# A change to a kernel

A Trainium2 kernel in raw Bass. Each change is traced through the code before it is run; then its result is given, and at the end why.

## The inputs

From the reference program:

~~~python
D_MODEL = 1024
BATCH = 1
SEQ = 512
DEPTH = 1
CHUNK = 64
N_META = 16
LEAD_PAD = 112
QBLOCK = 128
MIX_WIDTH = D_MODEL
RET_HEADS = 4
RET_DIM = MIX_WIDTH // 2 // RET_HEADS
DSA_HEADS = 8
DSA_OUT_DIM = MIX_WIDTH // 2 // DSA_HEADS
DSA_KV_DIM = 128
DSA_QK_DIM = DSA_KV_DIM
IDX_HEADS = 8
IDX_DIM = 64
DSA_TOPK_MAX = 256
ROPE_THETA = 10000.0
PEER_HEADS = 8
PEER_NKEYS = 128
PEER_N_EXPERTS = PEER_NKEYS * PEER_NKEYS
PEER_KEY_DIM = 256
PEER_TOPK = 16
PEER_BLOCK = 128
EPS = 1e-6
NEG = -1e30
SPLIT_SIZES = (RET_HEADS * RET_DIM,) * 4 + (DSA_HEADS * DSA_QK_DIM, DSA_KV_DIM, DSA_KV_DIM,
                                            IDX_HEADS * IDX_DIM, IDX_DIM, IDX_HEADS)
IN_WIDTH = sum(SPLIT_SIZES)
kernel_name = "hybrid_retention_dsa_peer_meta"
_drawn_inputs = setup_inputs
def setup_inputs(seed: int = 0) -> dict:
    key = jax.random.key(seed)
    ks = jax.random.split(key, 12)
    f32 = jnp.float32
    x = jax.random.normal(ks[0], (BATCH, SEQ, D_MODEL), f32)
    meta_tokens = jax.random.normal(ks[1], (N_META, D_MODEL), f32)
    norm_mix = 1.0 + 0.02 * jax.random.normal(ks[2], (DEPTH, D_MODEL), f32)
    w_in = jax.random.normal(ks[3], (DEPTH, D_MODEL, IN_WIDTH), f32) * D_MODEL ** -0.5
    w_uv = jax.random.normal(ks[4], (DEPTH, DSA_HEADS, DSA_KV_DIM, DSA_OUT_DIM), f32) * DSA_KV_DIM ** -0.5
    w_out = jax.random.normal(ks[5], (DEPTH, MIX_WIDTH, D_MODEL), f32) * MIX_WIDTH ** -0.5
    norm_ffn = 1.0 + 0.02 * jax.random.normal(ks[6], (DEPTH, D_MODEL), f32)
    peer_wq = jax.random.normal(ks[7], (DEPTH, D_MODEL, PEER_HEADS, PEER_KEY_DIM), f32) * D_MODEL ** -0.5
    peer_subkeys = jax.random.normal(ks[8], (DEPTH, PEER_HEADS, 2, PEER_NKEYS, PEER_KEY_DIM // 2), f32) * (PEER_KEY_DIM // 2) ** -0.5
    peer_u = jax.random.normal(ks[9], (DEPTH, PEER_N_EXPERTS, D_MODEL), f32) * D_MODEL ** -0.5
    peer_v = jax.random.normal(ks[10], (DEPTH, PEER_N_EXPERTS, D_MODEL), f32) * PEER_HEADS ** -0.5
    norm_final = 1.0 + 0.02 * jax.random.normal(ks[11], (D_MODEL,), f32)
    return {"x": x, "meta_tokens": meta_tokens, "norm_mix": norm_mix, "w_in": w_in,
            "w_uv": w_uv, "w_out": w_out, "norm_ffn": norm_ffn, "peer_wq": peer_wq,
            "peer_subkeys": peer_subkeys, "peer_u": peer_u, "peer_v": peer_v,
            "norm_final": norm_final}
def setup_inputs(seed=0):
    import zlib
    import numpy as np
    out = dict(_drawn_inputs(seed))
    spreads = {}
    factors = {}
    for name, (base, spread) in spreads.items():
        noise = np.random.default_rng([zlib.crc32(name.encode()), seed]).standard_normal(out[name].shape)
        drawn = base * np.exp(spread * noise) if base else spread * noise
        out[name] = __import__('jax').numpy.asarray(drawn.astype(out[name].dtype))
    for name, factor in factors.items():
        out[name] = (out[name] * factor).astype(out[name].dtype)
    return out
~~~

## The kernel

This version passes the check below. Parts that the changes do not touch are left out, as marked.

~~~python
from contextlib import ExitStack
import numpy as np
import concourse.bass as bass
from concourse import mybir
P = 128
D = 1024
KT = D // P
META = 16
FRAMES = 512
NB = FRAMES // P
ROWS = META + FRAMES
CHUNK = 64
RET_HEADS, RET_DIM = 4, 128
DSA_HEADS, DSA_DIM, DSA_OUT = 8, 128, 64
IDX_HEADS, IDX_DIM = 8, 64
# ... lines 16 to 18 left out
EPS = 1e-6
# ... lines 20 to 32 left out
CHUNKS = [
    ("iq", [(IQ, 512)], False),
    ("misc", [(DK, 256), (IK, IDX_DIM + IDX_HEADS)], True),
    ("dq0", [(DQ, 512)], False),
    ("dq1", [(DQ + 512, 512)], False),
    ("rk", [(RK, 512)], True),
    ("rv", [(RV, 512)], True),
    ("rq", [(RQ, 512)], False),
# ... lines 41 to 47 stand in the diff
ROUTE_TILES = 24
DENSE_BLOCKS = NB - 1
DENSE = DENSE_BLOCKS * P
SLOTS = PEER_HEADS * PEER_TOPK
ZERO_ROWS = 4
WQ_RING = 3
ZERO_STORES = P // ZERO_ROWS
def tables():
    f = np.float32
    pos = np.concatenate([np.arange(META, ROWS), np.arange(META)]).astype(f)
    out = {}
    for name, d in (("rope128", RET_DIM), ("rope64", IDX_DIM)):
# ... lines 60 to 70 left out
    seen = (m // CHUNK) <= (n // CHUNK)
# ... lines 72 to 79 left out
    out["iota"] = np.tile(np.arange(P, dtype=f), (P, 1))
    return out
def program(nc, io):
    with ExitStack() as ctx:
        in_phase, lasting = [], []
        def sem(name):
            in_phase.append(nc.alloc_semaphore(name))
            return in_phase[-1]
# ... lines 88 to 94 left out
        def sb(name, shape, dt=F32, c=None, side=None):
            return (c or ctx).enter_context(nc.sbuf_tensor(name, shape, dt, side=side))
        def sb_high(name, shape, dt=F32, c=None):
            return sb(name, shape, dt, c, "right")
        ident = sb("ident", [P, P])
        iota = sb("iota", [P, P])
        psum = ctx.enter_context(nc.psum_tensor("psum", [P, 8, 512], F32))
        gates_d = nc.dram_tensor("gate_map", (NKEYS, P, DENSE), F32, kind="Internal").ap()
        acts_d = nc.dram_tensor("up_acts", (NKEYS, P, DENSE), F32, kind="Internal").ap()
        acts_s = nc.dram_tensor("up_acts_sparse", (NKEYS, P, P), F32, kind="Internal").ap()
        g_row_d = nc.dram_tensor("g_ffn_row_d", (1, D), F32, kind="Internal").ap()
        base = dict(nc=nc, io=io, sem=sem, sb=sb, psum=psum, ident=ident, iota=iota, gates_d=gates_d, acts_d=acts_d, acts_s=acts_s)
        with ExitStack() as rows_ctx:
            mixed = sb("mixed", [P, NB, D], c=rows_ctx)
# ... lines 109 to 112 left out
            ret = dict(
                rq_t=sb_high("rq_t", [P, RET_HEADS, FRAMES], c=high),
                rk_t=sb_high("rk_t", [P, RET_HEADS, ROWS], c=high),
                rv=sb_high("rv", [P, NB + 1, 512], c=high),
            )
            st = dict(
                dq_t=sb("dq_t", [P, DSA_HEADS, FRAMES], c=stream),
                dk_t=sb("dk_t", [P, ROWS], c=stream),
                dv=sb("dv", [P, NB + 1, DSA_DIM], c=stream),
                bias=sb("sel_bias", [P, NB, ROWS], c=stream),
                gate=sb("gate", [P, NB, 512], c=stream),
            )
            st.update(rq_t=ret["rq_t"], rk_t=ret["rk_t"], rv=ret["rv"])
            with ExitStack() as c2:
                hi = sb("h_hi", [P, KT, ROWS], F32R, c=c2)
# ... lines 128 to 135 stand in the diff
            ret["decay_m"] = sb_high("decay_m", [META, RET_HEADS, FRAMES], c=high)
            ret["ret_scores"] = sb_high("ret_scores", [P, 2, NB + 1, FRAMES], c=high)
            heads = NB * DSA_HEADS
            ab = dict(
                sums=sb("ret_sums", [P, RET_HEADS, FRAMES], c=stream),
                stats=sb("ret_stats", [P, RET_HEADS, NB, 6], c=stream),
                moments=sb("ret_moments", [P, RET_HEADS, NB, 2], c=stream),
                rstd=sb("ret_rstd", [P, RET_HEADS, NB], c=stream),
                var=sb("ret_var", [P, RET_HEADS, NB], c=stream),
                ret_step=sb("ret_step", [P, RET_HEADS, NB], c=stream),
                masked=sb("att_masked", [P, 3, ROWS], c=stream),
                probs=sb("att_probs", [P, 3, ROWS], c=stream),
# ... lines 148 to 163 left out
                step=sb("ffn_step", [P, NB], c=stream),
            )
            ss = sb("ss_ffn", [P, NB, 2], c=stream)
# ... lines 167 to 173 left out
            with ExitStack() as c:
# ... lines 175 to 180 left out
                with ExitStack() as c3:
                    wq = TileStream(c3, "wq", lasting_sem, sb, psum, (0, 1), WQ_RING, WQ_RING)
                    mix_rows(ab, st, ret, mixed, x_hi, x_lo, ws_out, ss, wq, ut, g_row_d=g_row_d, **base)
                    with ExitStack() as c4:
                        route(c4, x_hi, x_lo, places, expert, gates, zeroed, wq, ut, **base)
                high.close()
                g_final = sb_high("g_final", [P, D], c=c)
                g_final_in = lasting_sem("g_final_in")
                with ExitStack() as c2:
# ... lines 190 to 336 stand in the diff
def three_pass(nc, out, l_hi, l_lo, r_hi, r_lo, first, last):
    nc.tensor.matmul(out, l_hi, r_hi, start=first, stop=False)
    nc.tensor.matmul(out, l_hi, r_lo, start=False, stop=False)
    return nc.tensor.matmul(out, l_lo, r_hi, start=False, stop=last)
class WeightStream:
    def __init__(self, c, name, sem, sb, ring=WRING):
        self.ring = ring
        self.raw = sb("raw_" + name, [P, RAWRING, 512], c=c)
        self.hi = sb("whi_" + name, [P, ring, 512], F32R, c=c)
        self.lo = sb("wlo_" + name, [P, ring, 512], F32R, c=c)
        self.loaded = [sem(f"w_loaded_{name}{i}") for i in range(RAWRING)]
        self.hi_done = sem("w_hi_" + name)
        self.lo_done = sem("w_lo_" + name)
        self.used = sem("w_used_" + name)
def load_unit(sp, ws, u, pieces):
    if u >= RAWRING:
        sp.wait_ge(ws.lo_done, u - RAWRING + 1)
    at = 0
    for src in pieces:
        w = src.shape[1]
        sp.dma_start(ws.raw[:, u % RAWRING, at:at + w], src).then_inc(ws.loaded[u % RAWRING], 16)
        at += w
def split_hi(nc, act, ws, u, loads, w):
    act.wait_ge(ws.loaded[u % RAWRING], 16 * loads)
    if u >= ws.ring:
        act.wait_ge(ws.used, u - ws.ring + 1)
    nc.scalar.activation(ws.hi[:, u % ws.ring, 0:w], ws.raw[:, u % RAWRING, 0:w], ACT.Copy).then_inc(ws.hi_done, 1)
def split_lo(eng_ops, eng, ws, u, w):
    eng.wait_ge(ws.hi_done, u + 1)
    eng_ops.tensor_tensor(ws.lo[:, u % ws.ring, 0:w], ws.raw[:, u % RAWRING, 0:w],
                            ws.hi[:, u % ws.ring, 0:w].bitcast(F32), ALU.subtract).then_inc(ws.lo_done, 1)
def loads_by_unit(counts):
    seen, out = [0] * RAWRING, []
    for u, n in enumerate(counts):
        seen[u % RAWRING] += n
        out.append(seen[u % RAWRING])
    return out
IN_UNITS = [(ci, k) for ci in range(len(CHUNKS)) for k in range(KT)]
IN_SEEN = loads_by_unit([len(CHUNKS[ci][1]) for ci, _ in IN_UNITS])
def in_unit(io, u):
    ci, k = IN_UNITS[u]
    return [io["w_in"][k * P:(k + 1) * P, c0:c0 + w] for c0, w in CHUNKS[ci][1]]
def key_width(b):
    return META + (b + 1) * P
def pieces(b):
    w = key_width(b)
# ... lines 383 to 389 stand in the diff
    relu = sb("idx_relu", [P, 4, PIECE], c=c)
    top8 = sb("idx_top8", [P, 8], c=c)
# ... lines 392 to 397 stand in the diff
    idx_added = sem("idx_added")
    masked_off = sem("idx_masked_off")
    top_done = sem("idx_top_done")
    replaced = sem("idx_replaced")
    bias_done = sem("idx_bias_done")
    tables_in = sem("rope_in")
    first_decay_in = sem("first_decay_in")
    proj_done = sem("proj_done")
# ... lines 406 to 409 left out
    copied = sem("plain_copied")
    outs = []
    for ci, (name, _, meta) in enumerate(CHUNKS):
# ... lines 413 to 416 left out
    nrot = {i: n for n, i in enumerate(rotated)}
    nplain = {i: n for n, i in enumerate(plain)}
    units, seen = IN_UNITS, IN_SEEN
# ... lines 420 to 440 left out
    def rows(b):
        return META if b == NB else P
    def wait_output(eng, i):
        ci = outs[i][0]
        if i == last_out[ci]:
            eng.wait_ge(ws.used, (ci + 1) * KT)
        else:
            eng.wait_ge(proj_done, i - ci + 1)
    def rope_parts(name, b):
        if name == "misc":
            return [(0, 1, 128, rope128, 0), (256, 1, 64, rope64, 128)]
        if name == "iq":
            return [(0, 8, 64, rope64, 0)]
        return [(0, 4, 128, rope128, 0)]
# ... lines 455 to 467 stand in the diff
                n = nrot[i]
                _, name, b = outs[i]
                r = rows(b)
                pe.wait_ge(rot_done, n + 1)
                if n >= 2:
                    pe.wait_ge(turned_copied, n - 1)
                tiles = 2 if name == "misc" else 4
                for t in range(tiles):
                    last = nc.tensor.transpose(psum[:, 4 + n % 2, t * P:t * P + r], rot[0:r, n % 2, t * P:(t + 1) * P],
                                               ident[0:r, 0:r])
                last.then_inc(rot_turned, 1)
            def index_scores(j):
                b, h, x = items[j]
                w = pieces(b)[1]
                if j == 0:
                    pe.wait_ge(turned_copied, nrot[first_item - 4] + 1)
                if j >= 2:
                    pe.wait_ge(relu_done, j - 1)
# ... lines 486 to 494 stand in the diff
                        pe.wait_ge(cos_done, nrot[j] + 1)
                    if j in nplain:
                        pe.wait_ge(copied, nplain[j] + 1)
                w = widths[ci]
                col = 0 if b == NB else META + b * P
                for k in range(KT):
                    u = ci * KT + k
                    if b == 0:
                        pe.wait_ge(ws.lo_done, u + 1)
                    s = u % ws.ring
                    last = three_pass(nc, psum[:, i % 4, 0:w], hi[:, k, col:col + P], lo[:, k, col:col + P],
                                      ws.hi[:, s, 0:w], ws.lo[:, s, 0:w], k == 0, k == KT - 1)
                    if i == last_out[ci]:
# ... lines 508 to 515 stand in the diff
                if i in nrot:
                    turn(i)
        def dve_rotate(dve, i):
            n = nrot[i]
            _, name, b = outs[i]
            r, bank = rows(b), psum[:, i % 4, :]
# ... lines 522 to 524 left out
            for src, heads, w, table, dst in rope_parts(name, b):
# ... lines 526 to 529 left out
                if heads == 1:
# ... lines 531 to 533 left out
                    last = nc.vector.tensor_tensor(tss[:, 0, 1], x[:, 0, 0], table[0:r, b, 2], ALU.mult)
                else:
                    cos = table[0:r, b, 0].unsqueeze(1).unsqueeze(1).broadcast_to([r, heads, 2, half])
                    nc.vector.tensor_tensor(tc, x, cos, ALU.mult)
                    for t in range(2):
                        sin = table[0:r, b, 1 + t].unsqueeze(1).broadcast_to([r, heads, half])
                        last = nc.vector.tensor_tensor(tss[:, :, t], x[:, :, 1 - t], sin, ALU.mult)
            last.then_inc(cos_done, 1)
        def dve_add(dve, j):
# ... lines 543 to 546 left out
            if j == 0:
                dve.wait_ge(copied, nplain[first_item - 4] + 1)
            if h == 0:
                nc.vector.tensor_scalar(r, relu[:, j % 4, 0:w], iw[:, b, 0:1], None, ALU.mult).then_inc(idx_added, 1)
            else:
                dve.wait_ge(idx_added, j - pieces(b)[0] + 1)
                nc.vector.scalar_tensor_tensor(out=r, in0=relu[:, j % 4, 0:w], scalar=iw[:, b, h:h + 1],
                                               in1=r, op0=ALU.mult, op1=ALU.add).then_inc(idx_added, 1)
        def dve_round(dve, q, t):
# ... lines 556 to 567 left out
            dve.wait_ge(replaced, n)
            if t == ROUNDS - 1:
                nc.vector.tensor_scalar(r, r, TAKEN, NEG, ALU.not_equal, ALU.mult).then_inc(bias_done, 1)
                dve.wait_ge(bias_done, q + 1)
                nc.vector.memset(unseen, NEG).then_inc(masked_off, 1)
# ... lines 573 to 584 stand in the diff
                    dve_round(dve, q, t)
                for j in items_at(i)[2:]:
                    dve_add(dve, j)
# ... lines 588 to 597 stand in the diff
                if i not in nrot:
                    continue
                n = nrot[i]
                r = rows(b)
                pool.wait_ge(cos_done, n + 1)
                if n >= 2:
                    pool.wait_ge(rot_turned, n - 1)
                if name == "misc":
                    nc.gpsimd.tensor_tensor(rot[0:r, n % 2, 0:192], t_cos[0:r, n % 2, 0:192], t_sin[0:r, n % 2, 0:192], ALU.add)
                    nc.gpsimd.tensor_tensor(rot[0:r, n % 2, 192:256], t_cos[0:r, n % 2, 128:192],
                                            t_sin[0:r, n % 2, 128:192], ALU.add).then_inc(rot_done, 1)
                else:
                    nc.gpsimd.tensor_tensor(rot[0:r, n % 2, :], t_cos[0:r, n % 2, :], t_sin[0:r, n % 2, :],
                                            ALU.add).then_inc(rot_done, 1)
        @block.scalar
        def _(act):
            def copy_turned(i):
                n = nrot[i]
                _, name, b = outs[i]
                act.wait_ge(rot_turned, n + 1)
                bank = psum[:, 4 + n % 2, :]
                r = rows(b)
                col = META + b * P if b < NB else 0
                if name == "misc":
                    nc.scalar.activation(st["dk_t"][:, col:col + r], bank[:, 0:r], ACT.Copy)
                    nc.scalar.activation(ik_t[:, col:col + r], bank[:, P:P + r], ACT.Copy).then_inc(turned_copied, 1)
                    return
                v = bank.rearrange("p (h n) -> p h n", n=P)[:, :, 0:r]
                if name == "rk":
                    dst = st["rk_t"][:, :, col:col + r]
                else:
                    tile, h0 = {"iq": (iq_t, 0), "dq0": (st["dq_t"], 0), "dq1": (st["dq_t"], 4), "rq": (st["rq_t"], 0)}[name]
                    dst = tile[:, h0:h0 + 4, b * P:(b + 1) * P]
                nc.scalar.activation(dst, v, ACT.Copy).then_inc(turned_copied, 1)
            def copy_plain(i):
                _, name, b = outs[i]
                wait_output(act, i)
# ... lines 635 to 667 stand in the diff
                if i in nrot:
                    copy_turned(i)
def refine_rstd(nc, dve, refined, n, rstd, var, step):
    at = 5 * n
    nc.vector.reciprocal(rstd, rstd).then_inc(refined, 1)
    dve.wait_ge(refined, at + 1)
    nc.vector.tensor_tensor(step, rstd, rstd, ALU.mult).then_inc(refined, 1)
    dve.wait_ge(refined, at + 2)
    nc.vector.tensor_tensor(step, step, var, ALU.mult).then_inc(refined, 1)
    dve.wait_ge(refined, at + 3)
    nc.vector.tensor_scalar(step, step, -0.5, 1.5, ALU.mult, ALU.add).then_inc(refined, 1)
    dve.wait_ge(refined, at + 4)
    nc.vector.tensor_tensor(rstd, rstd, step, ALU.mult).then_inc(refined, 1)
    dve.wait_ge(refined, at + 5)
def mix_rows(ab, st, ret, mixed, x_hi, x_lo, ws, ss, wq, ut, nc, io, sem, sb, psum, ident, g_row_d, **_):
    decay, decay_m, ret_scores = ret["decay"], ret["decay_m"], ret["ret_scores"]
    rq_t, rk_t, rv = ret["rq_t"], ret["rk_t"], ret["rv"]
    sums, stats, moments, rstd, var = ab["sums"], ab["stats"], ab["moments"], ab["rstd"], ab["var"]
# ... lines 686 to 691 left out
    xn = [raw_rows[:, 0], raw_rows[:, 1]] + [x[:].rearrange("p r n -> p (r n)")[:, 0:D] for x in (masked, probs)]
    tables_in = [sem(f"decay_in{h}") for h in range(RET_HEADS)]
    meta_in = sem("decay_meta_in")
    uv_in = sem("uv_in")
    g_turned = sem("g_row_turned")
    g_in = sem("g_row_in")
# ... lines 698 to 704 left out
    root = sem("ret_root")
    refined = sem("rstd_refined")
# ... lines 707 to 721 left out
    meta_turned = sem("meta_probs_turned")
# ... lines 723 to 735 left out
    squared = sem("out_squared")
    summed_up = sem("ffn_summed_up")
    mean_done = sem("ffn_mean")
    ffn_root = sem("ffn_root")
    scaled = sem("ffn_scaled")
# ... lines 741 to 744 left out
    LAST = NB - 1
    UNITS = NB * DSA_HEADS
    STEPS = UNITS + 4
    scale = float(DSA_DIM ** -0.5)
    HALF = KT // 2
    T_BANK, NORM_BANKS = 5, (2, 4, 6, 7, 5)
    seen = loads_by_unit([1] * (2 * KT))
# ... lines 752 to 770 left out
    def cols(p):
# ... lines 772 to 777 left out
    with nc.Block() as block:
        @block.sync
        def _(sp):
# ... lines 781 to 783 left out
            def load_rows(p):
                b = ORDER[p]
                sp.wait_ge(m_turned, 2 * p + 2)
                sp.dma_start(mixed[:, b], io["x"][b * P:(b + 1) * P, :]).then_inc(x_in[b], 16)
            sp.dma_start(decay_m[:], io["decay_meta"]).then_inc(meta_in, 16)
# ... lines 789 to 796 left out
            sp.dma_start(g_row[:], g_row_d[0:1, :].broadcast_to([P, D])).then_inc(g_in, 16)
# ... lines 798 to 811 left out
        def _(pool):
            nc.gpsimd.memset(ret_scores[:, :, 0, :], 0.0).then_inc(padded, 1)
            for i in range(UNITS):
                p, h = divmod(i, DSA_HEADS)
                pool.wait_ge(exp_done, i + 1)
                if h == 0 and p >= 2:
                    pool.wait_ge(meta_turned, p - 1)
                nc.gpsimd.tensor_copy(meta_probs[:, p % 2, h * META:(h + 1) * META],
                                      probs[:, i % 3, 0:META]).then_inc(meta_gathered, 1)
# ... lines 821 to 848 left out
                    last = nc.tensor.matmul(psum[:, 2 * (i % 2) + x, 0:w], st["dq_t"][:, h, b * P:(b + 1) * P],
                                            st["dk_t"][:, x * w:(x + 1) * w], start=True, stop=True)
# ... lines 851 to 866 left out
                    last = nc.tensor.matmul(psum[:, 6, 0:P], st["dv"][:, j + 1], probs_t[:, i % 2, j, :],
                                            start=(j == 0), stop=(j == b))
                last.then_inc(valued, 1)
            def turn_dv_meta():
                nc.tensor.transpose(psum[:, T_BANK, 0:META], st["dv"][0:META, 0], ident[0:META, 0:META]).then_inc(dv_meta_turned, 1)
# ... lines 872 to 1001 left out
        def _(dve):
            def decays(h):
                table, table_m = mixed[:, LAST, 0:FRAMES], mixed[0:META, LAST, FRAMES:2 * FRAMES]
                if h:
                    dve.wait_ge(tables_in[h], 16)
                    dve.wait_ge(meta_in, 16)
                    table, table_m = decay[:, h], decay_m[:, h]
# ... lines 1009 to 1039 left out
                nc.vector.tensor_tensor(mixed[:, :, hcols], mixed[:, :, hcols], st["gate"][:, :, hcols],
                                        ALU.mult).then_inc(gated, 1)
# ... lines 1042 to 1102 left out
            def scale_rows(p):
                if p == 0:
                    dve.wait_ge(g_in, 16)
                nc.vector.scalar_tensor_tensor(out=xn[p], in0=mixed[:, ORDER[p]], scalar=rstd_f[:, p:p + 1], in1=g_row[:],
                                               op0=ALU.mult, op1=ALU.mult).then_inc(scaled, 1)
# ... lines 1108 to 1183 left out
        def _(act):
# ... lines 1185 to 1188 left out
            def square(p, half):
                act.wait_ge(added, 2 * p + half + 1)
                nc.scalar.activation(xn[p][:, half * 512:half * 512 + 512], mixed[:, ORDER[p], half * 512:half * 512 + 512], ACT.Square,
                                     accum_out=ss[:, p, half:half + 1]).then_inc(squared, 1)
# ... lines 1193 to 1208 left out
            def exponentials(i):
# ... lines 1210 to 1214 left out
                nc.scalar.activation(probs[:, i % 3, 0:w], masked[:, i % 3, 0:w], ACT.Exp, bias=shift[:, i:i + 1],
                                     scale=scale, accum_out=total[:, i:i + 1]).then_inc(exp_done, 1)
# ... lines 1217 to 1271 left out
class TileStream:
# ... lines 1273 to 1276 left out
        self.hi = sb("ts_hi_" + name, [P, slots, KT, P], F32R, c=c)
        self.lo = sb("ts_lo_" + name, [P, slots, KT, P], F32R, c=c)
        self.bank = [psum[:, b, :] for b in banks]
        self.loaded = [sem(f"ts_loaded_{name}{i}") for i in range(raws)]
        self.hi_done = sem("ts_hi_" + name)
        self.lo_done = sem("ts_lo_" + name)
# ... lines 1283 to 1288 left out
    def split_hi(self, nc, act, n):
        act.wait_ge(self.loaded[n % self.raws], 16 * (n // self.raws + 1))
        if n >= self.slots:
            act.wait_ge(self.product_done, n - self.slots + 1)
        nc.scalar.activation(self.hi[:, n % self.slots], self.raw[:, n % self.raws], ACT.Copy).then_inc(self.hi_done, 1)
    def split_lo(self, eng_ops, eng, n):
        eng.wait_ge(self.hi_done, n + 1)
        eng_ops.tensor_tensor(self.lo[:, n % self.slots], self.raw[:, n % self.raws], self.hi[:, n % self.slots].bitcast(F32),
                              ALU.subtract).then_inc(self.lo_done, 1)
    def product(self, nc, pe, x_hi, x_lo, n, slot, first, bank=None):
# ... lines 1299 to 1326 left out
def route(c, x_hi, x_lo, places, expert, gates, zeroed, wq, ut, nc, io, sem, sb, psum, ident, iota, gates_d, acts_d, acts_s, **_):
    G = 4
# ... lines 1329 to 1364 left out
    step = sem("route_step")
# ... lines 1366 to 1385 left out
    with nc.Block() as block:
        @block.sync
        def _(sp):
            def load_q(j):
                wq.load(sp, io["peer_wq"], j)
            def next_up(t):
                ut.load(sp, io["peer_u"], t + ut.RAW)
                ut.store(sp, acts_d, acts_s, t)
            def store_zeros(x):
                rows = slice(x * ZERO_ROWS, (x + 1) * ZERO_ROWS)
                sp.dma_start(gates_d[:, rows], zeros[:].unsqueeze(1).broadcast_to([P, ZERO_ROWS, DENSE])).then_inc(zeroed, 16)
            load_q(G)
            sp.dma_start(sub_keys[:], io["sub_keys"]).then_inc(keys_in, 16)
            for j in range(G + 1, G + WQ_RING):
                load_q(j)
            for t in range(2, ut.RAW):
                ut.load(sp, io["peer_u"], t)
            sp.wait_ge(zeros_done, 1)
            for n in range(STEPS):
                for j in queries[n]:
                    if j + WQ_RING < SETS:
                        load_q(j + WQ_RING)
                for t in ups[n]:
                    next_up(t)
                for x in range(n * ZERO_STORES // STEPS, (n + 1) * ZERO_STORES // STEPS):
                    store_zeros(x)
            for t in range(sel_up, ROUTE_TILES):
                next_up(t)
# ... lines 1414 to 1448 left out
        def _(act):
            def split_q(j):
                wq.split_hi(nc, act, j)
            def copy_q(j):
# ... lines 1453 to 1456 left out
                bank = wq.bank[j % 2] if j < 2 or j >= G else psum[:, 2 + j, :]
# ... lines 1458 to 1497 left out
        def _(dve):
# ... lines 1499 to 1601 left out
            for b in range(NB):
                last = nc.vector.tensor_tensor(gates[:, b], gates[:, b],
# ... lines 1604 to 1619 left out
        def _(pool):
# ... lines 1621 to 1627 left out
            for n in range(STEPS):
# ... lines 1629 to 1635 left out
                for x in range(2):
                    head = 2 * g + x
                    for rows, width, at in ((slice(0, WIDE), K, 0), (slice(WIDE, K), NARROW, SPLIT_AT)):
                        shape = [P, rows.stop - rows.start, width]
                        last = nc.gpsimd.tensor_tensor(
# ... lines 1641 to 1659 left out
        self.rows = sb_high("sparse_rows", [P, self.GATHERED, D], c=c)
# ... lines 1661 to 1666 left out
def experts(c, x_hi, x_lo, acc, places, expert, gates, zeroed, ut, dn, ss, rstd, g_final, g_final_in, nc, io, sem, sb, psum, ident, iota, gates_d,
# ... lines 1668 to 1671 left out
    BODY = GATHERED
# ... lines 1673 to 1698 left out
    squared = sem("acc_squared")
    summed_up = sem("final_summed_up")
    mean_done = sem("final_mean")
    root = sem("final_root")
    refined = sem("final_refined")
    scaled = sem("final_scaled")
# ... lines 1705 to 1712 left out
    with nc.Block() as block:
        @block.vector
        def _(dve):
# ... lines 1716 to 1734 left out
            def weigh(body):
                cols = slice(body * BODY, (body + 1) * BODY)
# ... lines 1737 to 1766 left out
            def scale_rows(n):
                b = FINAL[n]
                if n == 0:
                    dve.wait_ge(g_final_in, 16)
                for half in range(2):
                    dcols = slice(half * 512, half * 512 + 512)
                    nc.vector.scalar_tensor_tensor(out=acc[:, b, dcols], in0=acc[:, b, dcols], scalar=rstd[:, 1, b:b + 1],
                                                   in1=g_final[:, dcols], op0=ALU.mult, op1=ALU.mult).then_inc(scaled, 1)
# ... lines 1775 to 1809 left out
        def _(pe):
            def down_bank(i, n, first, final):
                b, half = divmod(n, 2)
                cols, dcols = slice(b * P, (b + 1) * P), slice(half * 512, half * 512 + 512)
# ... lines 1814 to 1839 left out
        def _(act):
# ... lines 1841 to 1862 left out
            for n, b in enumerate(FINAL):
                for half in range(2):
                    dcols = slice(half * 512, half * 512 + 512)
                    act.wait_ge(acc_done, 2 * n + half + 1)
                    nc.scalar.activation(dn.rows[:, n, dcols], acc[:, b, dcols], ACT.Square,
                                         accum_out=ss[:, b, half:half + 1]).then_inc(squared, 1)
# ... lines 1869 to 1957 left out
    col = lambda g: np.ascontiguousarray(g.reshape(KT, P).T)
# ... lines 1959 to 1974 left out
def kernel(**inputs):
# ... lines 1976 to 1979 left out
    io = {k: nc.dram_tensor("in_" + k, v.shape, F32, kind="ExternalInput").ap() for k, v in arrays.items()}
# ... lines 1981 to 1984 left out
~~~

## The check

Each version is built for the chip and then run in the instruction-level simulator with its race detector on. The run must end, and the outputs must be finite and agree with the reference within bounds. A version can fail by a data race, a semaphore race, a deadlock, NaN or inf, wrong values, a read of memory that it has not written, or a refusal by the build. The simulator fills memory that was never written with NaN and refuses most reads of bytes that still belong to an earlier tile. The race detector takes semaphore waits and drains, with what follows from them, as order. Queue order serves between TensorE's matmuls and transposes, except in the row-tile case below; on another engine it does not order a compute instruction's write after an earlier compute instruction's read, whatever the distance. It also counts as data races, when nothing orders them, two engines on one PSUM bank and 32-partition quadrant, reads included; two matmuls from different row tiles of one tiling mode into one bank and quadrant; and two Pool instructions in which different Q7 cores both read or both write the same 16 partitions, the cores being counted from each operand's start partition. A wait on an engine's compute instruction covers its earlier compute instructions. Most reads of SBUF or PSUM bytes last written under another tensor's name are refused, padding included.

## Change 1, to the kernel above

~~~diff
--- before.py
+++ after.py
@@ -41,7 +41,6 @@
     ("rg", [(RG, 512)], False),
 ]
 MISC_W = 256 + IDX_DIM + IDX_HEADS
-FIRST_SPLIT = 4
 ROUND_COST = 150
 WRING = 16
 RAWRING = 4
@@ -128,8 +127,6 @@
                 lo = sb("h_lo", [P, KT, ROWS], F32R, c=c2)
                 ws = WeightStream(c2, "in", sem, sb)
                 with ExitStack() as c3:
-                    normed_inputs(c3, hi, lo, mixed, st, ws, **base)
-                with ExitStack() as c3:
                     project(c3, hi, lo, st, mixed, ws, **base)
             free_semaphores()
             ret["decay"] = sb_high("decay", [P, RET_HEADS, FRAMES], c=high)
@@ -190,147 +187,6 @@
                     dn = DownTiles(c2, sb, sb_high)
                     experts(c2, x_hi, x_lo, h2, places, expert, gates, zeroed, ut, dn, ss_final, rstd_final, g_final, g_final_in, **base)
             nc.clear_and_free_semaphores(in_phase + lasting)
-def normed_inputs(c, hi, lo, mixed, st, ws, **base):
-    nc, io, sem, sb, psum = (base[x] for x in ("nc", "io", "sem", "sb", "psum"))
-    ident, iota = base["ident"], base["iota"]
-    spare = st["gate"][0:META].rearrange("p b n -> p (b n)")
-    xm, xmn = spare[:, 0:D], spare[:, D:2 * D]
-    pads = (st["rv"][:, 0], st["dv"][:, 0])
-    xn = sb("xn_mix", [P, NB, D], c=c)
-    gcol = sb("gcol_mix", [P, KT], c=c)
-    mt = sb("mt_mix", [P, KT, META], c=c)
-    ss = sb("ss_mix", [P, NB + 1], c=c)
-    rstd = sb("rstd_mix", [P, NB + 1], c=c)
-    step = sb("step_mix", [P, NB + 1], c=c)
-    ident_in = sem("ident_in")
-    iota_in = sem("iota_in")
-    g_in = sem("g_in_mix")
-    rows_in = [sem(f"rows_in_mix{b}") for b in range(NB)]
-    meta_in = sem("meta_rows_in")
-    ss_init = sem("ss_init_mix")
-    squared = sem("squared_mix")
-    mean_done = sem("mean_mix")
-    root = sem("root_mix")
-    refined = sem("refined_mix")
-    scaled = sem("scaled_mix")
-    meta_turned = sem("meta_turned")
-    turned = sem("turned_mix")
-    hi_done = sem("hi_done_mix")
-    lo_done = sem("lo_done_mix")
-    mt_done = sem("mt_done_mix")
-    META_BANK = KT - 1
-    GROUPS = (slice(0, 3), slice(3, NB + 1))
-    EARLY_TURNS, LATE_TURNS = 20, 4
-    with nc.Block() as block:
-        @block.sync
-        def _(sp):
-            sp.dma_start(ident[:], io["ident"]).then_inc(ident_in, 16)
-            sp.dma_start(xm, io["meta_tokens"]).then_inc(meta_in, 16)
-            for b in range(NB):
-                sp.dma_start(mixed[:, b], io["x"][b * P:(b + 1) * P, :]).then_inc(rows_in[b], 16)
-            sp.dma_start(gcol[:], io["norm_mix"]).then_inc(g_in, 16)
-            for u in range(RAWRING):
-                load_unit(sp, ws, u, in_unit(io, u))
-            sp.dma_start(iota[:], io["iota"]).then_inc(iota_in, 16)
-            for u in range(RAWRING, KT):
-                load_unit(sp, ws, u, in_unit(io, u))
-            sp.wait_ge(iota_in, 16)
-        @block.gpsimd
-        def _(pool):
-            for rows in pads:
-                nc.gpsimd.memset(rows, 0.0)
-            pool.wait_ge(scaled, NB + 1)
-            for u in range(FIRST_SPLIT):
-                split_lo(nc.gpsimd, pool, ws, u, 512)
-        @block.vector
-        def _(dve):
-            def roots(g):
-                cols = GROUPS[g]
-                dve.wait_ge(squared, cols.stop)
-                nc.vector.tensor_scalar(ss[:, cols], ss[:, cols], 1.0 / D, EPS, ALU.mult, ALU.add).then_inc(mean_done, 1)
-                dve.wait_ge(root, g + 1)
-                refine_rstd(nc, dve, refined, g, rstd[:, cols], ss[:, cols], step[:, cols])
-            def scale_rows(b):
-                nc.vector.tensor_scalar(xn[:, b], mixed[:, b], rstd[:, b + 1:b + 2], None, ALU.mult).then_inc(scaled, 1)
-            nc.vector.memset(ss[:], 1.0).then_inc(ss_init, 1)
-            roots(0)
-            nc.vector.tensor_scalar(xmn, xm, rstd[0:META, 0:1], None, ALU.mult).then_inc(scaled, 1)
-            scale_rows(0)
-            scale_rows(1)
-            dve.wait_ge(g_in, 16)
-            dve.wait_ge(meta_turned, 1)
-            nc.vector.tensor_tensor(mt[:], psum[:, META_BANK, 0:KT * META].rearrange("p (k m) -> p k m", m=META),
-                                    gcol[:].unsqueeze(2).broadcast_to([P, KT, META]), ALU.mult).then_inc(mt_done, 1)
-            dve.wait_ge(mt_done, 1)
-            nc.vector.tensor_copy(hi[:, :, 0:META], mt[:]).then_inc(mt_done, 1)
-            dve.wait_ge(mt_done, 2)
-            nc.vector.tensor_tensor(lo[:, :, 0:META], mt[:], hi[:, :, 0:META].bitcast(F32), ALU.subtract).then_inc(mt_done, 1)
-            roots(1)
-            scale_rows(2)
-            scale_rows(3)
-            for k in range(KT):
-                dve.wait_ge(hi_done, k + 1)
-                nc.vector.scalar_tensor_tensor(
-                    out=lo[:, k, META:ROWS], in0=psum[:, k, :], scalar=gcol[:, k:k + 1],
-                    in1=hi[:, k, META:ROWS].bitcast(F32), op0=ALU.mult, op1=ALU.subtract).then_inc(lo_done, 1)
-        @block.scalar
-        def _(act):
-            def square_rows(b):
-                act.wait_ge(rows_in[b], 16)
-                nc.scalar.activation(xn[:, b], mixed[:, b], ACT.Square, accum_out=ss[:, b + 1:b + 2]).then_inc(squared, 1)
-            def roots(g):
-                cols = GROUPS[g]
-                act.wait_ge(mean_done, g + 1)
-                nc.scalar.activation(rstd[:, cols], ss[:, cols], ACT.Sqrt).then_inc(root, 1)
-            act.wait_ge(ident_in, 16)
-            load_root_table(nc, sb, c, "mix", ident)
-            act.wait_ge(ss_init, 1)
-            act.wait_ge(meta_in, 16)
-            nc.scalar.activation(xmn, xm, ACT.Square, accum_out=ss[0:META, 0:1]).then_inc(squared, 1)
-            square_rows(0)
-            square_rows(1)
-            roots(0)
-            square_rows(2)
-            square_rows(3)
-            roots(1)
-            for u in range(FIRST_SPLIT):
-                split_hi(nc, act, ws, u, IN_SEEN[u], 512)
-            act.wait_ge(g_in, 16)
-            for k in range(KT):
-                act.wait_ge(turned, k + 1)
-                nc.scalar.activation(hi[:, k, META:ROWS], psum[:, k, :], ACT.Copy,
-                                     scale=gcol[:, k:k + 1]).then_inc(hi_done, 1)
-        @block.tensor
-        def _(pe):
-            def turn(b, k):
-                return nc.tensor.transpose(psum[:, k, b * P:(b + 1) * P], xn[:, b, k * P:(k + 1) * P], ident[:])
-            def keep_busy(bank, n):
-                for _ in range(n):
-                    nc.tensor.transpose(psum[:, bank, 0:P], ident[:], ident[:])
-            pe.wait_ge(ident_in, 16)
-            pe.wait_ge(squared, 2)
-            keep_busy(0, EARLY_TURNS)
-            pe.wait_ge(scaled, 1)
-            for k in range(KT):
-                last = nc.tensor.transpose(psum[:, META_BANK, k * META:(k + 1) * META], xmn[:, k * P:(k + 1) * P],
-                                           ident[0:META, 0:META])
-            last.then_inc(meta_turned, 1)
-            for k in range(KT):
-                if k == META_BANK:
-                    pe.wait_ge(mt_done, 1)
-                for b in range(2):
-                    if k == 0:
-                        pe.wait_ge(scaled, b + 2)
-                    turn(b, k)
-            pe.wait_ge(scaled, 4)
-            for k in range(KT):
-                turn(2, k)
-            pe.wait_ge(scaled, 5)
-            for k in range(KT):
-                turn(3, k).then_inc(turned, 1)
-            for k in range(KT - 1):
-                pe.wait_ge(lo_done, k + 1)
-                keep_busy(k, LATE_TURNS)
 def load_root_table(nc, sb, c, name, ident):
     unused = sb("unused_root_" + name, [P, 1], c=c)
     nc.scalar.activation(unused[:], ident[:, 0:1], ACT.Sqrt)
@@ -383,7 +239,7 @@
     n = 1 if w <= 512 else 2
     return n, w // n
 PIECE = max(pieces(b)[1] for b in range(NB))
-def project(c, hi, lo, st, mixed, ws, nc, io, sem, sb, psum, ident, **_):
+def project(c, hi, lo, st, mixed, ws, nc, io, sem, sb, psum, ident, iota, **_):
     iq_t = sb("iq_t", [P, IDX_HEADS // 2, FRAMES], c=c)
     ik_t = sb("ik_t", [P, ROWS], c=c)
     iw = sb("iw", [P, NB, IDX_HEADS], c=c)
@@ -392,6 +248,40 @@
     bias = st["bias"]
     rope128 = sb("rope128", [P, NB + 1, 3, RET_DIM // 2], c=c)
     rope64 = sb("rope64", [P, NB + 1, 3, IDX_DIM // 2], c=c)
+    xm = st["gate"][0:META].rearrange("p b n -> p (b n)")[:, 0:D]
+    unused_meta = bias[0:META].rearrange("p b n -> p (b n)")[:, 0:D]
+    unused_rows = st["dq_t"][:].rearrange("p h n -> p (h n)").rearrange("p (b d) -> p b d", d=D)
+    pads = (st["rv"][:, 0], st["dv"][:, 0])
+    gcol = sb("gcol_mix", [P, KT], c=c)
+    mt = bias[:].rearrange("p b n -> p (b n)")[:, D:D + KT * META].rearrange("p (k m) -> p k m", m=META)
+    ss = sb("ss_mix", [P, NB + 1], c=c)
+    rstd = sb("rstd_mix", [P, NB + 1], c=c)
+    step = sb("step_mix", [P, NB + 1], c=c)
+    iw_scale = sb("iw_scale", [P, NB], c=c)
+    ident_in = sem("ident_in")
+    iota_in = sem("iota_in")
+    g_in = sem("g_in_mix")
+    rows_in = [sem(f"rows_in_mix{b}") for b in range(NB)]
+    meta_in = sem("meta_rows_in")
+    ss_init = sem("ss_init_mix")
+    squared = sem("squared_mix")
+    mean_done = sem("mean_mix")
+    root = sem("root_mix")
+    refined = sem("refined_mix")
+    meta_turned = sem("meta_turned")
+    turned = sem("turned_mix")
+    x_hi_done = sem("hi_done_mix")
+    x_lo_done = sem("lo_done_mix")
+    mt_done = sem("mt_done_mix")
+    tables_scaled = sem("tables_scaled")
+    BANKS = 4
+    META_BANK = 4 + (KT - 1) % BANKS
+    WARM = 12
+    LATE_K = KT - 2
+    def x_bank(k):
+        return psum[:, 4 + k % BANKS, :]
+    def turns_after(i):
+        return {0: [], 1: [], 2: [], 3: [], 4: [0, 1], 5: [2, 3]}.get(i, [i - 2])
     t_cos, t_sin, rot = (mixed[:, x].rearrange("p (s n) -> p s n", s=2) for x in range(3))
     idx_scored = sem("idx_scored")
     relu_done = sem("idx_relu_done")
@@ -455,13 +345,24 @@
     with nc.Block() as block:
         @block.sync
         def _(sp):
+            sp.dma_start(ident[:], io["ident"]).then_inc(ident_in, 16)
+            sp.dma_start(gcol[:], io["norm_mix"]).then_inc(g_in, 16)
+            for b in range(NB):
+                sp.dma_start(mixed[:, b], io["x"][b * P:(b + 1) * P, :]).then_inc(rows_in[b], 16)
+            for u in range(RAWRING):
+                load_unit(sp, ws, u, in_unit(io, u))
+            sp.dma_start(xm, io["meta_tokens"]).then_inc(meta_in, 16)
             sp.dma_start(rope128[:], io["rope128"]).then_inc(tables_in, 16)
             sp.dma_start(rope64[:], io["rope64"]).then_inc(tables_in, 16)
+            for u in range(RAWRING, KT):
+                load_unit(sp, ws, u, in_unit(io, u))
+            sp.dma_start(iota[:], io["iota"]).then_inc(iota_in, 16)
             for u in range(KT, len(units)):
                 load_unit(sp, ws, u, in_unit(io, u))
                 if u == len(units) // 2:
                     sp.dma_start(mixed[:, NB - 1, 0:FRAMES], io["decay"][:, 0]).then_inc(first_decay_in, 16)
                     sp.dma_start(mixed[0:META, NB - 1, FRAMES:2 * FRAMES], io["decay_meta"][:, 0]).then_inc(first_decay_in, 16)
+            sp.wait_ge(iota_in, 16)
         @block.tensor
         def _(pe):
             def turn(i):
@@ -486,9 +387,50 @@
                 s = slice(IDX_DIM * (h % 2), IDX_DIM * (h % 2) + IDX_DIM)
                 nc.tensor.matmul(psum[:, 6 + j % 2, 0:w], iq_t[s, h // 2, b * P:(b + 1) * P],
                                  ik_t[s, x * w:(x + 1) * w], start=True, stop=True).then_inc(idx_scored, 1)
+            def turn_in(b, k):
+                return nc.tensor.transpose(x_bank(k)[:, b * P:(b + 1) * P], mixed[:, b, k * P:(k + 1) * P], ident[:])
+            def first_product(b, k):
+                if b == 0:
+                    pe.wait_ge(x_lo_done, k + 1)
+                    pe.wait_ge(ws.lo_done, k + 1)
+                col = META + b * P
+                last = three_pass(nc, psum[:, b, 0:512], hi[:, k, col:col + P], lo[:, k, col:col + P],
+                                  ws.hi[:, k, 0:512], ws.lo[:, k, 0:512], k == 0, k == KT - 1)
+                if b == NB - 1:
+                    last.then_inc(ws.used, 1)
+                elif k == KT - 1:
+                    last.then_inc(proj_done, 1)
+            pe.wait_ge(ident_in, 16)
+            for _ in range(WARM):
+                nc.tensor.transpose(psum[:, 0, 0:P], ident[:], ident[:])
+            for b in range(NB):
+                pe.wait_ge(rows_in[b], 16)
+                for k in range(BANKS):
+                    last = turn_in(b, k)
+                    if b == NB - 1:
+                        last.then_inc(turned, 1)
+            for k in range(LATE_K):
+                for b in range(NB):
+                    first_product(b, k)
+                if k + BANKS < KT:
+                    for b in range(NB):
+                        last = turn_in(b, k + BANKS)
+                    last.then_inc(turned, 1)
+            for b in range(NB):
+                for k in range(LATE_K, KT):
+                    first_product(b, k)
+            pe.wait_ge(meta_in, 16)
+            for k in range(KT):
+                last = nc.tensor.transpose(psum[:, META_BANK, k * META:(k + 1) * META], xm[:, k * P:(k + 1) * P],
+                                           ident[0:META, 0:META])
+            last.then_inc(meta_turned, 1)
             for i, (ci, name, b) in enumerate(outs):
+                if i < NB:
+                    continue
                 for j in items_at(i)[:2]:
                     index_scores(j)
+                if i == NB:
+                    pe.wait_ge(mt_done, 3)
                 if i >= 4:
                     j = i - 4
                     if j in nrot:
@@ -508,8 +450,9 @@
                         last.then_inc(ws.used, 1)
                 if i != last_out[ci]:
                     last.then_inc(proj_done, 1)
-                if i - 2 in nrot:
-                    turn(i - 2)
+                for t in turns_after(i):
+                    if t in nrot:
+                        turn(t)
                 for j in items_at(i)[2:]:
                     index_scores(j)
             for i in (len(outs) - 2, len(outs) - 1):
@@ -573,12 +516,41 @@
                 dve.wait_ge(masked_off, 2 * q + 2)
         @block.vector
         def _(dve):
-            for u in range(FIRST_SPLIT, KT):
-                split_lo(nc.vector, dve, ws, u, 512)
+            def x_lo_part(k):
+                dve.wait_ge(x_hi_done, k + 1)
+                nc.vector.scalar_tensor_tensor(
+                    out=lo[:, k, META:ROWS], in0=x_bank(k), scalar=gcol[:, k:k + 1],
+                    in1=hi[:, k, META:ROWS].bitcast(F32), op0=ALU.mult, op1=ALU.subtract).then_inc(x_lo_done, 1)
+            nc.vector.memset(ss[:], 1.0).then_inc(ss_init, 1)
+            dve.wait_ge(g_in, 16)
+            for k in range(KT):
+                x_lo_part(k)
+                split_lo(nc.vector, dve, ws, k, 512)
+            dve.wait_ge(squared, NB + 1)
+            nc.vector.tensor_scalar(ss[:], ss[:], 1.0 / D, EPS, ALU.mult, ALU.add).then_inc(mean_done, 1)
+            dve.wait_ge(root, 1)
+            refine_rstd(nc, dve, refined, 0, rstd[:], ss[:], step[:])
             dve.wait_ge(tables_in, 32)
+            for table, w in ((rope128, 3 * RET_DIM // 2), (rope64, 3 * IDX_DIM // 2)):
+                frames = table[:, 0:NB].rearrange("p b t d -> p b (t d)")
+                nc.vector.tensor_tensor(frames, frames, rstd[:, 1:NB + 1].unsqueeze(2).broadcast_to([P, NB, w]),
+                                        ALU.mult).then_inc(tables_scaled, 1)
+                rows_m = table[0:META, NB].rearrange("p t d -> p (t d)")
+                nc.vector.tensor_scalar(rows_m, rows_m, rstd[0:META, 0:1], None, ALU.mult).then_inc(tables_scaled, 1)
+            nc.vector.tensor_scalar(iw_scale[:], rstd[:, 1:NB + 1], float(IDX_HEADS ** -0.5 * IDX_DIM ** -0.5), None,
+                                    ALU.mult).then_inc(tables_scaled, 1)
+            dve.wait_ge(tables_scaled, 5)
             for i in range(len(outs)):
                 if i in nrot:
                     dve_rotate(dve, i)
+                if i == 1:
+                    dve.wait_ge(meta_turned, 1)
+                    nc.vector.tensor_tensor(mt, psum[:, META_BANK, 0:KT * META].rearrange("p (k m) -> p k m", m=META),
+                                            gcol[:].unsqueeze(2).broadcast_to([P, KT, META]), ALU.mult).then_inc(mt_done, 1)
+                    dve.wait_ge(mt_done, 1)
+                    nc.vector.tensor_copy(hi[:, :, 0:META], mt).then_inc(mt_done, 1)
+                    dve.wait_ge(mt_done, 2)
+                    nc.vector.tensor_tensor(lo[:, :, 0:META], mt, hi[:, :, 0:META].bitcast(F32), ALU.subtract).then_inc(mt_done, 1)
                 for j in items_at(i)[:2]:
                     dve_add(dve, j)
                 for q, t in rounds_at[i]:
@@ -588,10 +560,12 @@
             dve.wait_ge(first_decay_in, 32)
         @block.gpsimd
         def _(pool):
+            for rows_0 in pads:
+                nc.gpsimd.memset(rows_0, 0.0)
             u = KT
             pool.wait_ge(ws.lo_done, KT)
             for i, (ci, name, b) in enumerate(outs):
-                want = min(len(units), (ci + 1) * KT + 2 * min(b + 1, NB))
+                want = min(len(units), (ci + 1) * KT + (KT if ci == 0 else 2 * min(b + 1, NB)))
                 while u < want:
                     split_lo(nc.gpsimd, pool, ws, u, widths[units[u][0]])
                     u += 1
@@ -635,33 +609,52 @@
                 r, bank = rows(b), psum[:, i % 4, :]
                 slot = 0 if b == NB else b + 1
                 if name == "rg":
-                    nc.scalar.activation(st["gate"][:, b], bank, ACT.Silu).then_inc(copied, 1)
+                    nc.scalar.activation(st["gate"][:, b], bank, ACT.Silu, scale=rstd[:, b + 1:b + 2]).then_inc(copied, 1)
                 elif name == "rv":
-                    nc.scalar.activation(st["rv"][0:r, slot], bank[0:r], ACT.Copy).then_inc(copied, 1)
+                    nc.scalar.activation(st["rv"][0:r, slot], bank[0:r], ACT.Copy, scale=rstd[0:r, slot:slot + 1]).then_inc(copied, 1)
                 else:
                     act.wait_ge(cos_done, nrot[i] + 1)
                     if b < NB:
-                        nc.scalar.activation(iw[:, b], bank[:, 256 + IDX_DIM:MISC_W], ACT.Copy,
-                                             scale=float(IDX_HEADS ** -0.5 * IDX_DIM ** -0.5))
-                    nc.scalar.activation(st["dv"][0:r, slot], bank[0:r, P:2 * P], ACT.Copy).then_inc(copied, 1)
+                        nc.scalar.activation(iw[:, b], bank[:, 256 + IDX_DIM:MISC_W], ACT.Copy, scale=iw_scale[:, b:b + 1])
+                    nc.scalar.activation(st["dv"][0:r, slot], bank[0:r, P:2 * P], ACT.Copy,
+                                         scale=rstd[0:r, slot:slot + 1]).then_inc(copied, 1)
             def index_relu(j):
                 w = pieces(items[j][0])[1]
                 act.wait_ge(idx_scored, j + 1)
                 if j >= 4:
                     act.wait_ge(idx_added, j - 3)
                 nc.scalar.activation(relu[:, j % 4, 0:w], psum[:, 6 + j % 2, 0:w], ACT.Relu).then_inc(relu_done, 1)
-            u = FIRST_SPLIT
+            def square_rows(b):
+                act.wait_ge(rows_in[b], 16)
+                nc.scalar.activation(unused_rows[:, b], mixed[:, b], ACT.Square, accum_out=ss[:, b + 1:b + 2]).then_inc(squared, 1)
+            act.wait_ge(ident_in, 16)
+            load_root_table(nc, sb, c, "mix", ident)
+            act.wait_ge(g_in, 16)
+            act.wait_ge(ss_init, 1)
+            for k in range(KT):
+                act.wait_ge(turned, k + 1)
+                nc.scalar.activation(hi[:, k, META:ROWS], x_bank(k), ACT.Copy, scale=gcol[:, k:k + 1]).then_inc(x_hi_done, 1)
+                split_hi(nc, act, ws, k, seen[k], 512)
+            act.wait_ge(meta_in, 16)
+            nc.scalar.activation(unused_meta, xm, ACT.Square, accum_out=ss[0:META, 0:1]).then_inc(squared, 1)
+            for b in range(NB):
+                square_rows(b)
+            act.wait_ge(mean_done, 1)
+            nc.scalar.activation(rstd[:], ss[:], ACT.Sqrt).then_inc(root, 1)
+            act.wait_ge(tables_scaled, 5)
+            u = KT
             for i, (ci, name, b) in enumerate(outs):
                 for j in items_at(i)[:2]:
                     index_relu(j)
-                want = min(len(units), (ci + 1) * KT + 2 * min(b + 1, NB))
+                want = min(len(units), (ci + 1) * KT + (KT if ci == 0 else 2 * min(b + 1, NB)))
                 while u < want:
                     split_hi(nc, act, ws, u, seen[u], widths[units[u][0]])
                     u += 1
                 if i in nplain:
                     copy_plain(i)
-                if i - 2 in nrot:
-                    copy_turned(i - 2)
+                for t in turns_after(i):
+                    if t in nrot:
+                        copy_turned(t)
                 for j in items_at(i)[2:]:
                     index_relu(j)
             for i in (len(outs) - 2, len(outs) - 1):
~~~

### Trace

1. Hunks in order.
 - `FIRST_SPLIT` goes, and so does the call and the body of `normed_inputs`.
 - `project` gains `iota`. It gets views `xm` (gate), `unused_meta` and `mt` (bias) and `unused_rows` (dq_t), tensors `gcol`, `ss`, `rstd`, `step`, `iw_scale`, and the semaphores of the removed block except `scaled`, plus `tables_scaled`.
 - Sync: loads ident, gcol, rows, units 0-7, meta, tables and iota.
 - PE: transposes raw rows into banks 4-7, runs chunk 0 with k outermost into banks 0-3, puts meta transposes in bank 7, and turns by `turns_after`.
 - DVE: `x_lo_part`, eight `split_lo`, rstd, table scaling, and the meta columns at `i == 1`.
 - Pool: pads, and a new `want`.
 - ACT: `hi`, squares, root, `scale=` operands.

2. Space. Per partition, printed tensors: hi and lo 33,792; weight stream 8,192 + 32,768 + 32,768 = 73,728; mixed 16,384; dq_t, dk_t, dv, bias, gate 37,696; rq_t, rk_t, rv 26,880; ident and iota 1,024. In `project`: iq_t 8,192, ik_t 2,112, iw 128, relu with PIECE 400 is 6,400, top8 32, ropes 5,760, so 22,624. The total is 212,128. New: 32+20+20+20+16+4 = 112, or 192 if each is padded to 32. That gives 212,320 against 212,992 (224 KiB less the 16 KiB scratch, as the Trainium skill's SBUF page has it). It fits by a few hundred bytes. Lines 109 to 112 are left out, so a small tensor there would count.

3. View bounds. dq_t is 4096 words, which is NB x 1024. bias is 2112 words; `unused_meta` takes 0:1024 and `mt` 1024:1152. `xm` takes 1024 of gate's 2048. All stay within one partition row.

4. Does the opening chain close into a cycle? Sync issues rows and units 0-3 without waits. Unit 4 waits `lo_done` 1. DVE reaches it after `x_hi_done` 1, which needs `turned` 1. PE increments `turned` during b = 3, for k = 0..3, after all four blocks of that k. ACT then does hi(0) and split_hi(0). For k = 4, `turned` 5 follows first_product(0..3, 0), which waits `x_lo_done` 1 and `ws.lo_done` 1; both are already reachable. At k = 3 the last refill gives `turned` 8. Nothing loops.

5. Is a bank refilled under a reader? Block k+4 goes to the bank of k after PE waits `x_lo_done` k+1. DVE read that bank after `x_hi_done` k+1, so ACT's read is covered too. Meta transposes use 4 + 7 % 4 = 7, after first_product(0, 7) waited `x_lo_done` 8. Closed.

6. Accumulation of chunk 0. Bank b receives k = 0..5 interleaved with the other banks, then k = 6, 7. One group per bank is open, so the start at k = 0 clears nobody else's bits. Warm transposes hit bank 0 before that start. Counts: `proj_done` reaches 3 from b = 0, 1, 2; `ws.used` reaches 8 from b = 3. `wait_output` asks `i + 1` for i < 3 and 8 for i = 3. These agree.

7. Weight ring. At i = 0 `want` is 16 on ACT and Pool, so u = 8..15 need no `used`. Loading unit 12 needs `lo_done` 9 from Pool, which needs hi_done 9, and ACT gives that after `tables_scaled` 5. That count is 2 + 2 + 1 = 5, and DVE reaches it through squared 5, root 1 and tables 32, none of which depends on unit 12. At i = 4, u = 16 needs `used` 1. Pool's two-engine use of `lo_done` starts after `lo_done` KT.

8. Could the delayed turns deadlock? PE at i = 4: mt_done 3, cos_done 1, product, turn 0 (rot_done 1) and turn 1 (rot_done 2). DVE reaches mt_done 3 after rotates 0 and 1 and `meta_turned`, issued before the loop. Pool n = 2 needs rot_turned 1, n = 3 needs 2; both exist after PE's i = 4. ACT at i = 4 waits cos_done 5 in `copy_plain(4)`. Rotate 4 presumably waits for its slot (lines 522 to 524 are left out); with two slots this needs rot_done 3, and Pool can give it. Then copies 0 and 1 run. PE at i = 5: turn 2 needs turned_copied 1, turn 3 needs 2. At i = 6 turn 4 needs turned_copied 3, which ACT gives at i = 5. Pool n = 4 needs rot_turned 3, from PE's i = 5. The orders match on PE and ACT.

9. Raw rows against rotation scratch: `t_cos` is in mixed[:, 0]. DVE writes there after `squared` 5 (ACT reads done) and after x_hi_done 8, which follows turned 8 (PE reads done). `rot` on Pool follows cos_done. The decay load into mixed[:, 3] at u = 32 follows lo_done 29, hence ACT's splits after the squares.

10. Same-engine hazards over the borrowed views. ACT's scratch in dq_t and its read of `xm` are followed by DVE's squared wait and ACT's `tables_scaled` wait before dq_t or gate is rewritten. DVE reads `mt` and later writes bias in `dve_add`. PE waits mt_done 3 before any index score, and relu results come from those. The wait in `dve_add` itself is among lines 543 to 546, left out. A relu wait is the one its input needs. PE's reads of `xm` precede later `proj_done` counts that ACT waits on.

11. Pads. Pool memsets rv[:, 0] and dv[:, 0]; ACT later writes rows 0:16 there. The barrier between them is gone. Pool's lo_done 9 comes after the memsets, PE waits it for chunk 1, and `proj_done` or `used` carries it to ACT. Ordered.

12. Bytes before first read: hi[:, k, META:ROWS] is complete before first_product. Columns 0:16 are written by DVE, and PE waits mt_done 3 before the first NB block. `ss` is memset to 1.0, so partitions 16..127 of column 0 are finite. `iota` is loaded and `iota_in` waited.

13. Values. RMS scaling commutes with the projection. Rotated outputs get rstd through the cos and sin tables (192 and 96 words per block, slot b+1; meta from column 0). iw uses `iw_scale`, while dv, rv and silu's gate use rstd. Each of the eight chunks is scaled exactly once. gcol stays inside hi and lo, the meta columns included.

14. Operand rules: scale as a [P, 1] pointer is legal on ACT. DVE's paired inputs start at partition 0, and each takes at most one PSUM tensor. Pool touches no PSUM. `refine_rstd` with n = 0 waits 1..5 on a fresh semaphore.

15. No fault is found on the printed lines. The riskiest new access is DVE's rotation writing over the raw rows in `mixed`, closed by `dve.wait_ge(squared, NB + 1)` together with `act.wait_ge(turned, k + 1)`. The remaining doubt lies in the narrow space margin and the hidden lines of `dve_rotate` and `dve_add`. The forecast is a pass.

Verdict before the run: it passes the check (chance of passing: 84 in 100).

### Result

The version passed the check. It also gave the right result on a Trainium2 chip.

## Why change 1 passed

A near version failed with a data race:

~~~text
RaceCondition: Single-core race (core 0)
WRITE(sel_bias) without proper synchronization with prior op WRITE(sel_bias) which is Activation instruction #18, but this WRITE is only synchronized with Activation instructions through #9.
Prior Instruction I-2272 : ACT Activation wait:S[meta_rows_in]>=16 out=[dt.float32@sel_bias_set:[[2112, 16], [1, 1024]], dt.float32@ss_mix_set:[[5, 16], [1, 1]]] in=[dt.float32@gate_set:[[2048, 16], [1, 1024]], 0, 1, 0] func=ActivationFunctionType.Square  update:S[squared_mix]++1
[cut]
~~~

From that version to this one:

~~~diff
--- before.py
+++ after.py
@@ -250,5 +250,6 @@
     rope64 = sb("rope64", [P, NB + 1, 3, IDX_DIM // 2], c=c)
     xm = st["gate"][0:META].rearrange("p b n -> p (b n)")[:, 0:D]
-    unused_rows = bias[:].rearrange("p b n -> p (b n)")[:, 0:D]
+    unused_meta = bias[0:META].rearrange("p b n -> p (b n)")[:, 0:D]
+    unused_rows = st["dq_t"][:].rearrange("p h n -> p (h n)").rearrange("p (b d) -> p b d", d=D)
     pads = (st["rv"][:, 0], st["dv"][:, 0])
     gcol = sb("gcol_mix", [P, KT], c=c)
@@ -626,5 +627,5 @@
             def square_rows(b):
                 act.wait_ge(rows_in[b], 16)
-                nc.scalar.activation(unused_rows, mixed[:, b], ACT.Square, accum_out=ss[:, b + 1:b + 2]).then_inc(squared, 1)
+                nc.scalar.activation(unused_rows[:, b], mixed[:, b], ACT.Square, accum_out=ss[:, b + 1:b + 2]).then_inc(squared, 1)
             act.wait_ge(ident_in, 16)
             load_root_table(nc, sb, c, "mix", ident)
@@ -636,5 +637,5 @@
                 split_hi(nc, act, ws, k, seen[k], 512)
             act.wait_ge(meta_in, 16)
-            nc.scalar.activation(unused_rows[0:META], xm, ACT.Square, accum_out=ss[0:META, 0:1]).then_inc(squared, 1)
+            nc.scalar.activation(unused_meta, xm, ACT.Square, accum_out=ss[0:META, 0:1]).then_inc(squared, 1)
             for b in range(NB):
                 square_rows(b)
~~~

The easiest place to break is the throwaway output of the five `ACT.Square` instructions. Only the sums in `ss` matter, yet each square also writes a full row, and ACT makes no wait on its own earlier squares.

In the near version all five wrote `unused_rows`, the same words of `bias`. Counting ACT instructions, one table load and eight pairs of `hi` copy and `split_hi` make 17, so #18 is the meta square. The later write is likely `square_rows(0)`. Its ordering reaches #9, `split_hi` of unit 3: ACT had waited `turned` 8, and PE issued those transposes after `ws.lo_done` 4. Nothing reaches #18.

The cut message does not name the later writer. Read this way, it shows the rule: a write after an earlier write on ACT needs synchronization, and queue order does not give it.

Here `unused_meta` is `bias` words 0:1024, and `unused_rows[:, b]` gives each row block its own 1024 words of `dq_t`. The five outputs are disjoint, and `mt` starts at word 1024. Later users of `dq_t` follow `dve.wait_ge(squared, NB + 1)` and `act.wait_ge(tables_scaled, 5)`.

The reuse of `mixed` as rotation scratch is held by the same `squared` wait and by `turned` 8.

The trace in hindsight. Step 15 decided it, but the trace only partly covers the real risk. Step 3 bounds the views, and step 10 orders "ACT's scratch in dq_t" against later users. Neither asks whether the five squares overlap one another, which is what the near version failed on; step 15 ranks the reuse of `mixed` instead.

Recounts agree: 212,128 bytes of printed tensors before the change, 212,320 padded, a few hundred spare; `tables_scaled` 5; `turned` 8; `lo_done` 29 at unit 32.

Steps 2, 8 and 10 rested partly on left-out lines: the tensors near the stream allocations, the slot wait in `dve_rotate`, and the wait in `dve_add`. The simulator pass settles those doubts for the simulator, and the separate chip run gave the right result.

To carry over. When a change borrows a live tensor as the unused output of repeated ScalarE instructions, check that those outputs are disjoint from one another or separated by a wait, as well as ordered against the tensor's later users.
